# A change to a kernel

A Trainium2 kernel in Tile. Each change is traced through the code before it is run; then its result is given, and at the end why.

## The inputs

From the reference program:

~~~python
D_MODEL = 2048
BATCH = 1
SEQ = 256
DEPTH = 2
N_REC = DEPTH // 2
N_ATTN = DEPTH - N_REC
LRU_WIDTH = D_MODEL
LRU_BLOCKS = 8
LRU_BLOCK_W = LRU_WIDTH // LRU_BLOCKS
CONV_WIDTH = 4
LRU_C = 8.0
HEAD_DIM = 64
N_HEADS = D_MODEL // HEAD_DIM
N_KV_HEADS = N_HEADS // 8
GROUP = N_HEADS // N_KV_HEADS
WINDOW = 128
BLOCK = 128
D_FF = ((8 * D_MODEL // 3 + 255) // 256) * 256
NORM_EPS = 1e-6
NEG_INF = -1e30
kernel_name = "yoco_rglru_swa_sink_hybrid"
_drawn_inputs = setup_inputs
def setup_inputs(seed: int = 0) -> dict:
    key = jax.random.key(seed)
    ks = jax.random.split(key, 24)
    f32 = jnp.float32
    def nrm(k, shape, fan_in):
        return jax.random.normal(k, shape, f32) * (fan_in ** -0.5)
    def gain(k, shape):
        return 1.0 + 0.02 * jax.random.normal(k, shape, f32)
    def bias(k, shape):
        return 0.01 * jax.random.normal(k, shape, f32)
    a8 = jax.random.uniform(ks[13], (N_REC, LRU_WIDTH), f32, 0.9, 0.999)
    s_lam = a8 ** (1.0 / LRU_C)
    lru_lambda = jnp.log(s_lam) - jnp.log1p(-s_lam)
    return {
        "x": jax.random.normal(ks[0], (BATCH, SEQ, D_MODEL), f32),
        "norm1_g": gain(ks[1], (DEPTH, D_MODEL)),
        "norm2_g": gain(ks[2], (DEPTH, D_MODEL)),
        "ffn_w_in": nrm(ks[3], (DEPTH, D_MODEL, 2 * D_FF), D_MODEL),
        "ffn_w_out": nrm(ks[4], (DEPTH, D_FF, D_MODEL), D_FF),
        "lru_w_in": nrm(ks[5], (N_REC, D_MODEL, 2 * LRU_WIDTH), D_MODEL),
        "lru_conv_w": nrm(ks[6], (N_REC, CONV_WIDTH, LRU_WIDTH), CONV_WIDTH),
        "lru_conv_b": bias(ks[7], (N_REC, LRU_WIDTH)),
        "lru_w_rg": nrm(ks[8], (N_REC, LRU_BLOCKS, LRU_BLOCK_W, LRU_BLOCK_W), LRU_BLOCK_W),
        "lru_b_rg": bias(ks[9], (N_REC, LRU_WIDTH)),
        "lru_w_ig": nrm(ks[10], (N_REC, LRU_BLOCKS, LRU_BLOCK_W, LRU_BLOCK_W), LRU_BLOCK_W),
        "lru_b_ig": bias(ks[11], (N_REC, LRU_WIDTH)),
        "lru_lambda": lru_lambda,
        "lru_w_out": nrm(ks[12], (N_REC, LRU_WIDTH, D_MODEL), LRU_WIDTH),
        "kv_norm_g": gain(ks[14], (D_MODEL,)),
        "w_kv": nrm(ks[15], (D_MODEL, 2 * N_KV_HEADS * HEAD_DIM), D_MODEL),
        "k_norm_g": gain(ks[16], (HEAD_DIM,)),
        "w_q": nrm(ks[17], (N_ATTN, D_MODEL, N_HEADS * HEAD_DIM), D_MODEL),
        "q_norm_g": gain(ks[18], (N_ATTN, HEAD_DIM)),
        "sinks": 0.5 * jax.random.normal(ks[19], (N_ATTN, N_HEADS), f32),
        "w_o": nrm(ks[20], (N_ATTN, N_HEADS * HEAD_DIM, D_MODEL), N_HEADS * HEAD_DIM),
    }
def setup_inputs(seed=0):
    import zlib
    import numpy as np
    out = dict(_drawn_inputs(seed))
    spreads = {}
    factors = {'norm1_g': 4.498,
     'norm2_g': 2.81,
     'lru_b_rg': 8.0,
     'lru_b_ig': 8.0,
     'kv_norm_g': 8.0,
     'k_norm_g': 8.0,
     'q_norm_g': 8.0,
     'sinks': 33.924}
    for name, (base, spread) in spreads.items():
        noise = np.random.default_rng([zlib.crc32(name.encode()), seed]).standard_normal(out[name].shape)
        drawn = base * np.exp(spread * noise) if base else spread * noise
        out[name] = __import__('jax').numpy.asarray(drawn.astype(out[name].dtype))
    for name, factor in factors.items():
        out[name] = (out[name] * factor).astype(out[name].dtype)
    return out
~~~

## The kernel

This version passes the check below. Parts that the changes do not touch are left out, as marked.

~~~python
import math
from collections import deque
from contextlib import ExitStack
import numpy as np
import concourse.bacc as bacc
import concourse.bass as bass
import concourse.tile as tile
from concourse import mybir
from concourse.bass_utils import run_bass_kernel_spmd
F32 = mybir.dt.float32
F32R = mybir.dt.float32r
AF = mybir.ActivationFunctionType
ALU = mybir.AluOpType
P = 128
D = 2048
T = 256
DFF = 5632
ND = D // P
NH = DFF // P
HD = 64
EPS = 1e-6
NEG = -1e30
GK = math.sqrt(2.0 / math.pi)
C_N1A, C_N2A, C_N1B, C_N2B, C_KVG = 0, 16, 32, 48, 64
C_CW, C_CB, C_BR, C_BI, C_LAM = 80, 144, 160, 176, 192
C_GK, C_GQ, C_SINK = 208, 209, 210
NPAR = 210 + 64
K_ONE, K_BLK, K_SEL0, K_SEL1, K_ID = 0, 128, 256, 384, 512
K_HS, K_MASK = 640, 642
NCON = 642 + 384
PAD = 152 + 32
class Val:
    def __init__(self, ap=None):
        self.ap = ap
        self.ready = False
class Trunk:
    LD = 4
    LC = 3
    ORDER = "x0 x1 x2 g0 x3 g1 y0 g2 g3 y1 g4 g5 y2 g6 g7 y3"
    NORM0 = 11
    NORM = 6
    MISC = 4
    SPARE = 500.0
    LATER = (740.0, 900.0, 1000.0)
    DEBT = 2500.0
    SYNC = (0, 1, 2)
    PLAIN = 4
    FAST = tuple(range(4, 21, 2))
    PAIRS = (0, 1, 2, 4, 5, 6, 7)
    EVEN = (0, 4)
    OWED = 9000.0
    BUSY = 780.0
    WORK = 37
    NEAR = 7
    MORE = 2800.0
    WARM = 30
    DVE_TICK = 640.0
    ACT_TICK = 800.0
    def __init__(self, ctx, tc, dram):
        self.tc, self.nc, self.d = tc, tc.nc, dram
        nc = self.nc
        const = ctx.enter_context(tc.tile_pool(name="const", bufs=1))
        psum = ctx.enter_context(tc.tile_pool(name="psum", bufs=1, space=bass.MemoryType.PSUM))
        self.par = const.tile([P, NPAR], F32, name="par")
        self.con = const.tile([P, NCON], F32, name="con")
        self.cc = const.tile([P, 32], F32, name="cc")
        self.rstd = [const.tile([P, T + 2], F32, name=f"rstd{i}") for i in range(2)]
        self.nm, self.nt = (const.tile([P, T + 2], F32, name=n) for n in ("nm", "nt"))
        self.r2 = const.tile([P, 2], F32, name="r2")
        self.rrs = [const.tile([P, 48], F32, name=f"rr{i}") for i in range(2)]
        self.zero = const.tile([P, P + T], F32R, name="zero")
        const.tile([P, PAD], F32, name="pad")
        self.raw = [const.tile([P, 1024], F32, name=f"raw{i}") for i in range(4)]
        self.hi = [const.tile([P, 1024], F32R, name=f"hi{i}") for i in range(4)]
        self.lo = [const.tile([P, 1024], F32R, name=f"lo{i}") for i in range(4)]
        self.tmps = deque(const.tile([P, T], F32, name=f"t{i}") for i in range(4))
        self.halves = deque(const.tile([P, T], F32, name=f"h{i}") for i in range(4))
        self.sq = deque(const.tile([P, T], F32, name=f"sq{i}") for i in range(3))
        self.acc = self.sq.popleft()
        self.whole = [deque((i, 0) for i in range(self.NEAR, self.WORK)), deque((i, 0) for i in range(self.NEAR))]
        self.stamp = 0
        self.tick = -2 * self.LD
        self.keep = False
        self.part = {(d, n): deque() for d in (F32, F32R) for n in (False, True)}
        self.spool = const
        for i in range(self.WORK):
            if i == self.NEAR:
                const.tile([P, 16], F32, name="step")
            const.tile([P, 4 * T], F32, tag=f"s{i}", name=f"s{i}")
        self.held = {}
        self.x, self.xt = [None] * 4, [None] * 4
        for i in range(4):
            self.place(i)
        self.dram = ctx.enter_context(tc.tile_pool(name="dram", bufs=1, space=bass.MemoryType.DRAM))
        self.away = {}
        self.sets = [[psum.tile([P, 512], F32, name=f"b{4 * i + j}") for j in range(4)] for i in range(2)]
        self.banks = deque(b for q in self.sets for b in q)
        self.misc = 0
        self.started = False
        self.jobs = []
        self.mixed = {}
        self.pend = deque()
        self.bg = deque()
        self.dve = 0.0
        self.act = 0.0
    def _n(self, ap):
        n = 1
        for s in ap.shape[1:]:
            n *= s
        return n
    def a(self, out, in_, func=AF.Copy, **kw):
        self.act += 100 + 0.833 * self._n(out)
        self.nc.scalar.activation(out, in_, func, **kw)
    def pe(self, ns):
        self.dve -= ns
        self.act -= ns
    def tt(self, out, a, b, op):
        self.dve += 69 + 1.042 * self._n(out)
        self.nc.vector.tensor_tensor(out, a, b, op)
    def stt(self, out, a, s, b, op0, op1):
        self.dve += 69 + 1.042 * self._n(out)
        self.nc.vector.scalar_tensor_tensor(out, a, s, b, op0, op1)
    def ts(self, out, a, s1, s2, op0, op1=None):
        self.dve += 69 + 0.6 * self._n(out)
        if op1 is None:
            self.nc.vector.tensor_scalar(out, a, s1, None, op0)
        else:
            self.nc.vector.tensor_scalar(out, a, s1, s2, op0, op1)
    def rcp(self, out, a):
        self.dve += 69 + 8.4 * self._n(out)
        self.nc.vector.reciprocal(out, a)
    def pool(self, dt, near):
        a, b = self.whole
        if near:
            return b or a
        if dt == F32 and a and b and not self.keep:
            return a if a[0][1] <= b[0][1] else b
        return a or b
    def double(self, dt=F32R, near=False):
        i, _ = self.pool(dt, near).popleft()
        s = self.spool.tile([P, 4 * T], dt, tag=f"s{i}", name=f"s{i}")
        self.held[id(s)] = (i, s)
        return s
    def place(self, i):
        n, _ = self.whole[0].pop() if self.tick < 0 else self.whole[1].popleft()
        s = self.spool.tile([P, 4 * T], F32, tag=f"s{n}", name=f"s{n}")
        self.held[id(s)] = (n, s)
        self.xt[i], self.x[i] = s, s[:, :].rearrange("p (f t) -> p f t", t=T)
    def park(self, i):
        self.away[i] = self.dram.tile([P, 4 * T], F32, name=f"away{self.tick}_{i}")
        self.nc.sync.dma_start(self.away[i][:, :], self.xt[i][:, :])
        self.free(self.xt[i])
    def fetch(self, i):
        self.place(i)
        self.nc.sync.dma_start(self.xt[i][:, :], self.away[i][:, :])
    def back(self, i):
        self.whole[i < self.NEAR].append((i, self.stamp))
    def halved(self, s):
        i, _ = self.held.pop(id(s))
        rec = {"i": i, "tile": s, "free": set()}
        out = []
        for h in range(2):
            v = s[:, 2 * T * h:2 * T * h + 2 * T]
            self.held[id(v)] = (rec, h, v)
            out.append(v)
        return out
    def slot(self, dt=F32R, near=False):
        part = self.part[dt, near]
        q = self.pool(dt, near)
        if part and (not q or part[0][2] <= q[0][1]):
            rec, h, _ = part.popleft()
            rec["free"].discard(h)
            v = rec["tile"][:, 2 * T * h:2 * T * h + 2 * T]
            self.held[id(v)] = (rec, h, v)
            return v
        at = q[0][1]
        a, b = self.halved(self.double(dt, near))
        rec = self.held.pop(id(b))[0]
        rec["near"] = near
        rec["free"].add(1)
        part.appendleft((rec, 1, at))
        return a
    def room_for(self, dt=F32R):
        return len(self.part[dt, False]) + 2 * self.spare()
    def spare(self):
        return sum(map(len, self.whole))
    def free(self, s):
        self.stamp += 1
        rec = self.held.pop(id(s))
        if len(rec) == 2:
            self.back(rec[0])
            return
        rec, h, v = rec
        part = self.part[v.dtype, rec.get("near", False)]
        rec["free"].add(h)
        if len(rec["free"]) == 2:
            mate = next(q for q in part if q[0] is rec)
            part.remove(mate)
            self.back(rec["i"])
        else:
            part.append((rec, h, self.stamp))
    def half(self):
        if self.halves:
            return self.halves.popleft()
        s = self.slot(F32)
        h = s[:, 0:T]
        self.held[id(h)] = (s, h)
        return h
    def free_half(self, h):
        if id(h) in self.held:
            self.free(self.held.pop(id(h))[0])
        else:
            self.halves.append(h)
    def t(self):
        b = self.tmps.popleft()
        self.tmps.append(b)
        return b
    def bank(self):
        return self.banks.popleft()
    def bank4(self):
        for q in self.sets:
            if all(any(b is c for c in self.banks) for b in q):
                for b in q:
                    self.drop(b)
                self.sets.remove(q)
                self.sets.append(q)
                return list(q)
        return [self.bank() for _ in range(4)]
    def drop(self, b):
        self.banks = deque(c for c in self.banks if c is not b)
    def free_bank(self, b):
        self.banks.append(b)
    def room(self):
        return self.misc < self.MISC and self.banks
    def mbank(self):
        self.misc += 1
        return self.banks.popleft()
    def free_mbank(self, b):
        self.misc -= 1
        self.banks.append(b)
    def spawn(self, gen):
        self.bg.append([self.tick, gen])
    def _step(self, task):
        try:
            w = next(task[1])
            if w:
                task[0] = self.tick + w
            return True
        except StopIteration:
            self.bg.remove(task)
            return False
    def run_bg(self):
        self.dve = min(max(self.dve - self.DVE_TICK, -self.SPARE), self.DEBT)
        self.act = min(max(self.act - self.ACT_TICK, -self.SPARE), self.DEBT)
        while self.dve < self.DVE_TICK and self.act < self.ACT_TICK:
            task = next((t for t in self.bg if t[0] <= self.tick), None)
            if task is None:
                break
            self._step(task)
    def half_tick(self):
        self.run_bg()
        self.tick += 1
    def need(self, v):
        while not v.ready:
            for task in list(self.bg):
                self._step(task)
                if v.ready:
                    break
        return v.ap
    def drain(self):
        while self.bg:
            for task in list(self.bg):
                self._step(task)
    def load(self, i):
        dma = self.nc.sync.dma_start
        raw, src = self.raw[i % 4], self.jobs[i][0]
        if i == 0:
            self.nc.scalar.dma_start(self.x[0][:, 0:2, :], self.d["x"][:, 0:2, :])
            self.nc.scalar.dma_start(self.par, self.d["par"])
            for h in range(2):
                dma(raw[:, 512 * h:512 * h + 512], src[:, 512 * h:512 * h + 512])
            dma(self.x[0][:, 2:4, :], self.d["x"][:, 2:4, :])
        else:
            dma(raw, src)
            if i < 4:
                dma(self.x[i], self.d["x"][:, 4 * i:4 * i + 4, :])
        if i == 4:
            dma(self.con, self.d["con"])
    def split(self, i):
        raw, hi, lo = self.raw[i % 4], self.hi[i % 4], self.lo[i % 4]
        if self.jobs[i][2]:
            self.mix(i, raw, hi, lo)
            return
        n = 512 if i == 0 else 1024
        for c in range(0, 1024, n):
            q = slice(c, c + n)
            self.nc.scalar.activation(hi[:, q], raw[:, q], AF.Copy)
            self.nc.vector.tensor_tensor(lo[:, q], raw[:, q], hi[:, q].bitcast(F32), ALU.subtract)
    def mix(self, i, raw, hi, lo):
        act, tt = self.nc.scalar.activation, self.nc.vector.tensor_tensor
        d = self.double(F32, True)
        near = self.jobs[i][2] == 1
        mh, ml = self.double(near=near), self.double(near=near)
        two = lambda ap: ap.rearrange("p (a c) -> p a c", c=T)
        q = slice(T, 4 * T)
        act(hi[:, q], raw[:, q], AF.Copy)
        tt(two(d[:, 0:2 * T]), two(raw[:, T:3 * T]), raw[:, 0:T].unsqueeze(1).to_broadcast([P, 2, T]), ALU.subtract)
        tt(d[:, 2 * T:3 * T], raw[:, 2 * T:3 * T], d[:, 0:T], ALU.add)
        tt(d[:, 3 * T:4 * T], raw[:, 3 * T:4 * T], d[:, 2 * T:3 * T], ALU.subtract)
        act(mh[:, :], d[:, :], AF.Copy)
        tt(lo[:, q], raw[:, q], hi[:, q].bitcast(F32), ALU.subtract)
        self.mark = tt(ml[:, :], d[:, :], mh[:, :].bitcast(F32), ALU.subtract)
        self.free(d)
        self.mixed[i] = (mh, ml)
        self.dve += self.MORE
    def stream(self):
        n = len(self.jobs)
        for i in range(-self.LD, n):
            self.tick = 2 * i
            if i + self.LD < n:
                self.load(i + self.LD)
            if 0 <= i + self.LC < n:
                self.split(i + self.LC)
            if i >= 0:
                self.at = i
                self.jobs[i][1](self.hi[i % 4], self.lo[i % 4])
            else:
                self.half_tick()
            self.run_bg()
        self.drain()
    PARTS = {"h": (1, 0, 2 * T), "a": (1, 0, T), "b": (1, T, 2 * T), "l": (0, 0, T)}
    def products(self, todo, ps, hi, lo, x2, begun, last):
        for n, (k, f, p) in enumerate(todo):
            if 2 * n in (len(todo), len(todo) + 1):
                self.half_tick()
            high, c0, c1 = self.PARTS[p]
            w = (hi if high else lo)[:, k * 512 + f * P:k * 512 + f * P + P]
            self.nc.tensor.matmul(ps[f][:, 0:c1 - c0], w, x2[k][:, c0:c1], start=f not in begun,
                                  stop=last and all(q[1] != f for q in todo[n + 1:]))
            begun.add(f)
    def group(self, src, nk, xs, done, last=False, sync=(), four=False, pre=None):
        st = {}
        both = [(k, f) for k in range(2) for f in range(4)]
        for c in range(nk // 2):
            def mm(hi, lo, c=c):
                if c == 0:
                    st["ps"] = self.bank4() if four else [self.bank() for _ in range(4)]
                    st["begun"] = set()
                if c == pre:
                    self.flush()
                x2 = [self.need(xs[2 * c + kt]) for kt in range(2)]
                if not self.started:
                    self.started = True
                    todo = [(k, f, p) for k in range(2) for q in ("ab", "l") for f in range(4) for p in q]
                elif c == nk // 2 - 1:
                    todo = [(k, f, p) for f in range(4) for k in range(2) for p in "abl"]
                else:
                    run = [(0, 0), (1, 0), (0, 1)] if c in sync else []
                    todo = [(k, f, p) for k, f in both if (k, f) not in run for p in "ab"]
                    at = sync.index(c) if run else 0
                    todo[at:at] = [(k, f, "h") for k, f in run]
                    todo += [(k, f, "l") for k, f in both]
                self.products(todo, st["ps"], hi, lo, x2, st["begun"], c == nk // 2 - 1)
                if last:
                    for q in x2:
                        self.free(q)
                if c == nk // 2 - 1:
                    done([(p, bool(sync) and f < 2) for f, p in enumerate(st["ps"])])
            self.jobs.append((src(c), mm, False))
    def pull(self, bank, o=None, r=None):
        ps, two = bank
        o = self.half() if o is None else o
        if two:
            t = self.t()
            self.a(t, ps[:, T:2 * T])
            self.tt(o, ps[:, 0:T], t, ALU.add)
            if r is not None:
                self.tt(o, o, r, ALU.mult)
        elif r is not None:
            self.tt(o, ps[:, 0:T], r, ALU.mult)
        else:
            self.a(o, ps[:, 0:T])
        self.free_bank(ps)
        return o
    def split_act(self, s, src):
        self.a(s[:, 0:T], src)
        self.tt(s[:, T:2 * T], src, s[:, 0:T].bitcast(F32), ALU.subtract)
    def gained(self, k, gains):
        xt = self.x[k // 4][:, k % 4, :]
        for col, vals in gains:
            g = self.par[:, col + k:col + k + 1]
            s = self.slot()
            self.a(s[:, 0:T], xt, scale=g)
            self.stt(s[:, T:2 * T], xt, g, s[:, 0:T].bitcast(F32), ALU.mult, ALU.subtract)
            vals[k].ap = s
            vals[k].ready = True
    def prep_tile(self, k, gains):
        self.gained(k, gains)
        yield
        yield from self.squares(k)
    def squares(self, k):
        xt = self.x[k // 4][:, k % 4, :]
        sq = self.sq.popleft()
        self.sq.append(sq)
        if k == 0:
            self.a(self.acc, xt, AF.Square)
        else:
            self.a(sq, xt, AF.Square)
            self.tt(self.acc, self.acc, sq, ALU.add)
        yield
    def rsqrt(self, y, m, t, log=False):
        if log:
            self.a(t, m, AF.Ln)
            self.a(y, t, AF.Exp, scale=-0.5)
        else:
            self.a(t, m, AF.Sqrt)
            self.rcp(y, t)
        self.tt(t, y, y, ALU.mult)
        self.tt(t, t, m, ALU.mult)
        self.ts(t, t, -0.5, 1.5, ALU.mult, ALU.add)
        self.tt(y, y, t, ALU.mult)
    def norm(self, r, wait=NORM):
        nc = self.nc
        yield wait
        while not self.room():
            yield 1
        ps = self.mbank()
        one = self.con[:, K_ONE:K_ONE + P]
        nc.tensor.matmul(ps[:, 0:T], one, self.acc, start=True, stop=True)
        for b in range(2):
            nc.tensor.matmul(ps[:, T + b:T + b + 1], self.acc[:, b * P:(b + 1) * P],
                             self.con[:, K_ONE:K_ONE + 1], start=True, stop=True)
        yield 1
        y = self.rstd[r]
        m, t = self.nm, self.nt
        self.ts(m, ps[:, 0:T + 2], 1.0 / D, EPS, ALU.mult, ALU.add)
        self.free_mbank(ps)
        self.rsqrt(y, m, t)
        self.rv[r].ready = True
    def residual(self, g, ps, gains, r, out=None):
        for f in range(4):
            xt = self.x[g][:, f, :]
            p, two = ps[f]
            self.tt(xt, xt, p[:, 0:T], ALU.add)
            if two:
                t = self.t()
                self.a(t, p[:, T:2 * T])
                self.tt(xt, xt, t, ALU.add)
            self.free_bank(p)
            if out is not None:
                self.nc.sync.dma_start(out[:, 4 * g + f, :], xt)
        if out is not None:
            return
        def task():
            for f in range(4):
                yield from self.prep_tile(4 * g + f, gains)
            if g == 3:
                yield from self.norm(r)
        self.spawn(task())
    def project(self, w, nk, xs, gains, r, out=None):
        for g in range(4):
            def done(ps, g=g):
                self.residual(g, ps, gains, r, out)
            self.group(lambda c, g=g: w[g, c], nk, xs, done, g == 3, () if out is not None and g == 3 else self.SYNC)
    def fast_group(self, src, xn, mx, g, done, final):
        nc = self.nc
        st = {"begun": set()}
        def put(h, x, w, n=1):
            b = h // 2
            nc.tensor.matmul(st["ps"][b][:, h % 2 * T:(h % 2 + n) * T], x, w, start=b not in st["begun"], stop=True,
                             skip_group_check=True)
            st["begun"].add(b)
        def plain(c, hi, lo):
            x2 = [self.need(xn[2 * c + kt]) for kt in range(2)]
            wide = []
            for kt in range(2):
                for i in range(2):
                    xh, xl = (x2[kt][:, q * T + i * P:q * T + i * P + P] for q in range(2))
                    for x, w in ((xh, hi), (xl, hi), (xh, lo)):
                        wide.append((2 - 2 * i, x, w[:, kt * 2 * T:kt * 2 * T + 2 * T]))
            todo = [(h + e, x, w[:, e * T:e * T + T]) for h, x, w in wide for e in range(2)]
            for k, t in enumerate(todo):
                if k == len(todo) // 2:
                    self.half_tick()
                put(*t)
        def fast(c, hi, lo):
# ... lines 487 to 508 left out
            def mm(hi, lo, c=c):
                if c == 0:
                    st["ps"] = self.bank4()
                if c == self.EVEN[1]:
                    self.flush()
                (fast if c in self.PAIRS else plain)(c, hi, lo)
                if c == 7:
                    done(st["ps"])
            self.jobs.append((src(c), mm, (c in self.PAIRS) + (c in self.EVEN)))
    def flush(self):
        while self.pend:
            self.pend.popleft()()
    def ffn(self, l, xs, r, gains, rn, col, out=None):
# ... lines 522 to 528 left out
        def normed():
            while not self.rv[r].ready:
                yield 1
            rs = self.rstd[r][:, 0:T]
            for p in range(8):
                while self.spare() < 4:
                    yield 1
                n, d = self.slot(F32), self.double()
# ... lines 537 to 566 left out
        def split():
            for p in range(NH // 2):
                while not raws[p].ready:
                    yield 1
                while self.spare() < 2:
                    yield 1
                s, d = raws[p].ap, self.double()
                v = d[:, :].rearrange("p (a b c) -> p a b c", a=2, b=2)
                self.a(v[:, :, 0, :], two(s))
                with self.tc.issue_after(self.mark.ins):
                    self.tt(v[:, :, 1, :], two(s), v[:, :, 0, :].bitcast(F32), ALU.subtract)
                self.free(s)
                for j, q in enumerate(self.halved(d)):
                    hid[2 * p + j].ap = q
                    hid[2 * p + j].ready = True
                yield
        def raw(g, s):
            raws[g].ap = s
            raws[g].ready = True
        for g in range(NH // 2):
            def start(ps, g=g):
# ... lines 588 to 590 left out
                def task():
                    while not self.rv[r].ready:
                        yield 1
                    while not self.room_for(F32):
                        yield 1
                    s = self.slot(F32)
# ... lines 597 to 645 left out
                def turn():
                    p = self.mbank()
                    for j in range(2):
                        for i in range(2):
                            nc.tensor.transpose(p[:, j * T + i * P:j * T + i * P + P],
                                                h[:, (1 - i) * T + j * P:(1 - i) * T + j * P + P],
                                                self.con[:, K_ID:K_ID + P])
                    s = self.slot(F32)
                    self.a(s, p)
                    self.free_mbank(p)
                    self.free(h)
                    raw(g, s)
# ... lines 658 to 667 left out
                def begin():
                    self.spawn(normed())
                    self.DEBT = self.OWED
                    self.usual, self.DVE_TICK = self.DVE_TICK, self.BUSY
                    self.keep = True
# ... lines 673 to 675 left out
        def end():
            self.DEBT = Trunk.DEBT
            self.DVE_TICK = self.usual
            self.keep = False
# ... lines 680 to 682 left out
    def with_(self, job, first):
        src, mm, fast = job
        def both(hi, lo):
            first()
            mm(hi, lo)
        return src, both, fast
# ... lines 689 to 708 left out
    def scaled(self, o, bank):
        if self.rv[0].ready:
            self.pull(bank, o, self.rstd[0][:, 0:T])
        else:
            self.late.append(o)
            self.pull(bank, o)
    def rescale(self):
        while not self.rv[0].ready:
            yield 1
        for o in self.late:
            self.tt(o, o, self.rstd[0][:, 0:T], ALU.mult)
            yield
        self.late = []
    def lru(self, gains, rn):
# ... lines 723 to 793 left out
        def recur(v):
            A = lambda s: s[:, 0:T]
            B = lambda s: s[:, T:2 * T]
# ... lines 797 to 823 left out
        def y_group(g):
            def done(ps):
# ... lines 826 to 830 left out
                def task():
# ... lines 832 to 843 left out
                    for f in range(4):
                        s, o = th[f]
                        k = 4 * g + f
                        self.stt(o, o, 1.0, v[f], ALU.add, ALU.mult)
                        while not hs[k].ready:
                            yield 1
                        h = hs[k].ap[:, 0:T]
# ... lines 851 to 867 left out
    def kv(self, xs, r, gains):
# ... lines 869 to 874 left out
        def done(ps):
# ... lines 876 to 879 left out
            def task():
                while not self.rv[r].ready:
                    yield 1
                rs = self.rstd[r][:, 0:T]
# ... lines 884 to 894 left out
                for j in range(2):
                    while not self.room():
                        yield 1
                    p2.append(self.mbank())
# ... lines 899 to 902 left out
                for j in range(2):
                    A, B = (sl[j][:, h * T:(h + 1) * T] for h in range(2))
# ... lines 905 to 912 left out
                for h in range(4):
                    while not self.room():
                        yield 1
                    p = self.mbank()
# ... lines 917 to 945 left out
                    def more():
                        for k in range(ND):
                            self.gained(k, gains)
                            yield
# ... lines 950 to 966 left out
                        nc.tensor.matmul(o, xh, wh, start=k == 0, stop=False)
                        nc.tensor.matmul(o, xh, wl, start=False, stop=False)
                        nc.tensor.matmul(o, xl, wh, start=False, stop=k == ND - 1)
                for q in x2:
                    self.free(q)
                if c == 7:
                    done(ps)
            self.jobs.append((w[c], mm, False))
    def attn(self, xs, r, gains, rn):
        nc, con, par = self.nc, self.con, self.par
        w = self.d["w_q"]
        at = [Val() for _ in range(ND)]
        r2 = self.r2
        self.pairs = 0
        one = con[:, K_ID:K_ID + P]
        blocks = ((0, 0, P), (1, P, 3 * P))
        def head_pair(k, qt, rr):
            yield 1
            while not (self.kd[k // 4].ready and self.v[0].ready and self.v[1].ready):
                yield 1
            kd, f = self.kd[k // 4].ap, k % 4
            sm = self.half()
            mx, nm, es, den = (sm[:, 4 * i:4 * i + 4] for i in range(4))
            ps, sc = [], []
            for hh in range(2):
                while not self.room():
                    yield 1
                ps.append(self.mbank())
            for hh in range(2):
                for b, c0, c1 in blocks:
                    w = qt[:, hh * T + b * P:hh * T + b * P + P]
                    for j in range(2):
                        nc.tensor.matmul(ps[hh][:, c0:c1], w, kd[j][:, 0:c1 - c0], start=j == 0, stop=j == 1)
            self.pe(520)
            yield 1
            for hh in range(2):
                while not self.room_for(F32):
                    yield 1
                s = self.slot(F32)
                sc.append(s)
                for b, c0, c1 in blocks:
                    i = b * 2 + hh
                    self.dve += 69 + 1.042 * (c1 - c0)
                    nc.vector.tensor_tensor_reduce(
                        s[:, c0:c1], ps[hh][:, c0:c1], con[:, K_MASK + c0:K_MASK + c1],
                        rr[:, b * 8 + f * 2 + hh:b * 8 + f * 2 + hh + 1],
                        par[:, C_SINK + 4 * k + hh:C_SINK + 4 * k + hh + 1], ALU.add, ALU.max,
                        accum_out=mx[:, i:i + 1])
                yield
            for p in ps:
                self.free_mbank(p)
            self.free(qt)
            self.ts(nm, mx, -1.0, None, ALU.mult)
            self.tt(es, par[:, C_SINK + 4 * k:C_SINK + 4 * k + 4], mx, ALU.subtract)
            self.a(es, es, AF.Exp)
            for hh in range(2):
                for b, c0, c1 in blocks:
                    i = b * 2 + hh
                    o = sc[hh][:, c0:c1]
                    self.a(o, o, AF.Exp, bias=nm[:, i:i + 1], accum_out=den[:, i:i + 1])
                yield
            self.tt(den, den, es, ALU.add)
            self.rcp(den, den)
            for hh in range(2):
                for b, c0, c1 in blocks:
                    i = b * 2 + hh
                    o = sc[hh][:, c0:c1]
                    self.ts(o, o, den[:, i:i + 1], None, ALU.mult)
                yield
            self.free_half(sm)
            yield 2
            ps, pT = [], []
            for hh in range(2):
                while not self.room():
                    yield 1
                p = self.mbank()
                for j in range(3):
                    nc.tensor.transpose(p[:, j * P:(j + 1) * P], sc[hh][:, j * P:(j + 1) * P], one)
                ps.append(p)
                self.pe(400)
            yield 1
            for hh in range(2):
                s = self.slot(F32)
                pT.append(s)
                self.a(s[:, 0:384], ps[hh][:, 0:384])
                self.free_mbank(ps[hh])
                self.free(sc[hh])
                yield
            yield 2
            while not self.room():
                yield 1
            p = self.mbank()
            c = (k // 4) * HD
            v0, v1 = (q.ap[:, c:c + HD] for q in self.v)
            for c0, c1, o0, vb in ((0, P, 0, v0), (P, T, P, v0), (T, 3 * P, P, v1)):
                for hh in range(2):
                    nc.tensor.matmul(p[HD * hh:HD * hh + HD, o0:o0 + P], vb, pT[hh][:, c0:c1],
                                     start=c0 < T, stop=c0 != P)
            for t in pT:
                self.free(t)
            self.pe(650)
            yield 1
            s = self.slot()
            self.split_act(s, p[:, 0:T])
            self.free_mbank(p)
            at[k].ap = s
            at[k].ready = True
            self.pairs += 1
            if self.pairs == ND:
                for q in self.kvs:
                    self.free(q)
            yield
        def finish(g, ps):
            cut = lambda ap, c: ap.rearrange("p (h c) -> p h c", c=c)
            qs = {}
            for u in range(2):
                for b in range(2):
                    while self.room_for() < 2:
                        yield 1
                    s = self.slot()
                    qs[u, b] = s
                    v, o = cut(s[:, :], P), cut(ps[b][:, u * T:u * T + T], HD)
                    self.a(v[:, :, 0:HD], o)
                    self.tt(v[:, :, HD:P], o, v[:, :, 0:HD].bitcast(F32), ALU.subtract)
                    yield
            rr, m, t = (self.rrs[g % 2][:, 16 * i:16 * i + 16] for i in range(3))
            for b in range(2):
                s = self.slot(F32)
                self.a(s[:, :], ps[b][:, :], AF.Square)
                self.dve += 69 + 1.042 * 512
                nc.vector.tensor_reduce(m[:, 8 * b:8 * b + 8], cut(s[:, :], HD), mybir.AxisListType.X, ALU.add)
                self.free(s)
                self.free_bank(ps[b])
                yield
            while not self.rv[r].ready:
                yield 1
            rt = self.rstd[r][:, T:T + 2]
            if g == 0:
                self.stt(r2, rt, 1.0 / HD, rt, ALU.mult, ALU.mult)
            for b in range(2):
                self.ts(m[:, 8 * b:8 * b + 8], m[:, 8 * b:8 * b + 8], r2[:, b:b + 1], EPS, ALU.mult, ALU.add)
            self.rsqrt(rr, m, t, True)
            for b in range(2):
                self.ts(rr[:, 8 * b:8 * b + 8], rr[:, 8 * b:8 * b + 8], rt[:, b:b + 1],
                        1.0 / math.sqrt(HD), ALU.mult, ALU.mult)
            yield 1
            for f in range(4):
                while not self.room():
                    yield 1
                p = self.mbank()
                for hh in range(2):
                    for b in range(2):
                        i, c = f % 2 * 2 + hh, hh * T + b * P
                        nc.tensor.transpose(p[:, c:c + P], qs[f // 2, b][:, i * P:i * P + P].bitcast(F32), one)
                self.pe(440)
                yield 1
                while not self.room_for():
                    yield 1
                qt = self.slot()
                self.a(qt[:, :], p[:, :])
                self.free_mbank(p)
                if f % 2:
                    for b in range(2):
                        self.free(qs[f // 2, b])
                self.spawn(head_pair(4 * g + f, qt, rr))
                yield 2
        def queries(g, c):
            st = self.qst
            def mm(hi, lo):
                if c == 0:
                    st[g] = [self.bank() for _ in range(2)]
                x2 = [self.need(xs[2 * c + kt]) for kt in range(2)]
                for kt in range(2):
                    wh, wl = (q[:, kt * 512:kt * 512 + 512] for q in (hi, lo))
                    for b in range(2):
                        xh, xl = (x2[kt][:, i * T + b * P:i * T + b * P + P] for i in range(2))
                        for x, q in ((xh, wh), (xl, wh), (xh, wl)):
                            nc.tensor.matmul(st[g][b][:, :], x, q, start=c + kt == 0 and x is xh and q is wh,
                                             stop=c == 7 and kt == 1 and q is wl)
                    if kt == 0:
                        self.half_tick()
                if g == 3:
                    for q in x2:
                        self.free(q)
                if c == 7:
                    self.spawn(finish(g, st[g]))
            self.jobs.append((w[g, c], mm, False))
        self.qst = {}
        for g in range(4):
            for c in range(8):
                queries(g, c)
        self.project(self.d["w_o"], ND, at, gains, rn)
    def run(self):
        nc, d = self.nc, self.d
        self.rv = {i: Val() for i in range(4)}
        self.rstd = {0: self.rstd[0], 1: self.rstd[1], 2: self.rstd[0], 3: self.rstd[1]}
        vals = lambda: [Val() for _ in range(ND)]
        self.xs0, x1, xk, x2, x3 = (vals() for _ in range(5))
        def first():
            for k in range(ND):
                self.gained(k, [(C_N1A, self.xs0)])
                yield 2 * (k == 1)
            for k in range(ND):
                yield from self.squares(k)
            yield from self.norm(0, self.NORM0)
            self.decay()
        self.spawn(first())
        nc.vector.memset(self.zero[:, :].bitcast(F32), 0.0)
        p = self.bank()
        for _ in range(self.WARM):
            nc.tensor.matmul(p[:, 0:T], self.zero[:, 0:P], self.zero[:, P:P + T], start=True, stop=True)
        self.free_bank(p)
        self.lru([(C_N2A, x1)], 1)
        self.ffn(0, x1, 1, [(C_KVG, xk)], 2, C_N2A)
        self.kv(xk, 2, [(C_N1B, x2)])
        self.attn(x2, 2, [(C_N2B, x3)], 3)
        self.ffn(1, x3, 3, None, None, C_N2B, d["out"])
        self.stream()
def tiles(w):
    k, f = w.shape
    w = np.asarray(w).reshape(k // 256, 2, P, f // 512, 512)
    return np.ascontiguousarray(w.transpose(3, 0, 2, 1, 4)).reshape(f // 512, k // 256, P, 1024)
def feat(v):
    return v.reshape(-1, P).T
def constants():
    i = np.arange(P)
    con = np.zeros((P, NCON), np.float32)
    con[:, K_ONE:K_ONE + P] = 1.0
    con[:, K_BLK:K_BLK + P] = (i[:, None] // HD) == (i[None, :] // HD)
    con[:, K_SEL0:K_SEL0 + P] = i[:, None] == (i[None, :] % HD)
    con[:, K_SEL1:K_SEL1 + P] = i[:, None] == (HD + i[None, :] % HD)
    con[:, K_ID:K_ID + P] = np.eye(P)
    con[:, K_HS:K_HS + 2] = (i[:, None] // HD) == np.arange(2)[None, :]
    own = np.where(i[None, :] <= i[:, None], 0.0, NEG)
    prev = np.where(i[None, :] > i[:, None], 0.0, NEG)
    con[:, K_MASK:K_MASK + 384] = np.concatenate([own, prev, own], axis=1)
    return con
def kernel(x, norm1_g, norm2_g, ffn_w_in, ffn_w_out, lru_w_in, lru_conv_w, lru_conv_b,
           lru_w_rg, lru_b_rg, lru_w_ig, lru_b_ig, lru_lambda, lru_w_out,
           kv_norm_g, w_kv, k_norm_g, w_q, q_norm_g, sinks, w_o):
    arr = {}
    arr["x"] = np.ascontiguousarray(np.asarray(x)[0].T.reshape(ND, P, T).transpose(1, 0, 2))
    par = [feat(norm1_g[0]), feat(norm2_g[0]), feat(norm1_g[1]), feat(norm2_g[1]), feat(kv_norm_g)]
    par += [feat(lru_conv_w[0][j]) for j in range(4)]
    par += [feat(lru_conv_b[0]), feat(lru_b_rg[0]), feat(lru_b_ig[0]), feat(lru_lambda[0])]
    par += [np.tile(k_norm_g, 2)[:, None], np.tile(q_norm_g[0], 2)[:, None]]
    sk = np.asarray(sinks)[0].reshape(16, 1, 2)
    par += [np.tile(np.tile(sk, (1, 2, 1)).reshape(1, 64), (P, 1))]
    arr["par"] = np.ascontiguousarray(np.concatenate([np.asarray(p) for p in par], axis=1))
    arr["con"] = constants()
    arr["lru_in"] = tiles(lru_w_in[0])
    g = np.stack([np.asarray(lru_w_rg)[0], np.asarray(lru_w_ig)[0]], axis=1)
    arr["gate"] = np.ascontiguousarray(g.reshape(8, 2, 2, P, 256).transpose(0, 3, 1, 2, 4)).reshape(8, P, 1024)
    arr["lru_out"] = tiles(lru_w_out[0])
    arr["kv"] = tiles(w_kv)[0]
    arr["w_q"] = tiles(w_q[0])
    arr["w_o"] = tiles(w_o[0])
    for l in range(2):
        wi = np.asarray(ffn_w_in)[l].reshape(D, 2, NH // 2, 2 * P)[:, ::-1].transpose(0, 2, 1, 3).reshape(D, 2 * DFF)
        arr[f"ffn_in{l}"] = tiles(wi)
        arr[f"ffn_out{l}"] = tiles(ffn_w_out[l])
    nc = bacc.Bacc("TRN2", target_bir_lowering=False, num_devices=1, dynamic_dma_scratch_size=2048)
    dram = {n: nc.dram_tensor(f"in_{n}", v.shape, F32, kind="ExternalInput").ap() for n, v in arr.items()}
    dram["out"] = nc.dram_tensor("out_y", (P, ND, T), F32, kind="ExternalOutput").ap()
    with tile.TileContext(nc) as tc:
        with ExitStack() as ctx:
            trunk = Trunk(ctx, tc, dram)
            trunk.run()
    r = run_bass_kernel_spmd(nc, [{f"in_{n}": v for n, v in arr.items()}], core_ids=[0])
    y = r.results[0]["out_y"]
    return np.ascontiguousarray(y.transpose(1, 0, 2).reshape(1, D, T).transpose(0, 2, 1))
~~~

## The check

Each version is built for the chip and then run in the instruction-level simulator with its race detector on. The run must end, and the outputs must be finite and agree with the reference within bounds. A version can fail by a data race, a semaphore race, a deadlock, NaN or inf, wrong values, a read of memory that it has not written, or a refusal by the build. The simulator fills memory that was never written with NaN and refuses most reads of bytes that still belong to an earlier tile. Tile gives a tile its slot at its first write; tiles of one tag take their slots in the order in which the code first writes them, while other ready work may be reordered; a deadlock over slots is found when the kernel is built. The race detector takes semaphore waits and drains, with what follows from them, as order. Queue order serves between TensorE's matmuls and transposes, except in the row-tile case below; on another engine it does not order a compute instruction's write after an earlier compute instruction's read, whatever the distance. It also counts as data races, when nothing orders them, two engines on one PSUM bank and 32-partition quadrant, reads included; two matmuls from different row tiles of one tiling mode into one bank and quadrant; and two Pool instructions in which different Q7 cores both read or both write the same 16 partitions, the cores being counted from each operand's start partition. A wait on an engine's compute instruction covers its earlier compute instructions. Most reads of SBUF or PSUM bytes last written under another tensor's name are refused, padding included.

## Change 1, to the kernel above

~~~diff
--- before.py
+++ after.py
@@ -38,6 +38,7 @@
     LC = 3
     ORDER = "x0 x1 x2 g0 x3 g1 y0 g2 g3 y1 g4 g5 y2 g6 g7 y3"
     NORM0 = 11
+    XLOAD = {2: 1, 5: 2, 7: 3}
     NORM = 6
     MISC = 4
     SPARE = 500.0
@@ -282,8 +283,9 @@
             dma(self.x[0][:, 2:4, :], self.d["x"][:, 2:4, :])
         else:
             dma(raw, src)
-            if i < 4:
-                dma(self.x[i], self.d["x"][:, 4 * i:4 * i + 4, :])
+            if i in self.XLOAD:
+                n = self.XLOAD[i]
+                dma(self.x[n], self.d["x"][:, 4 * n:4 * n + 4, :])
         if i == 4:
             dma(self.con, self.d["con"])
     def split(self, i):
~~~

### Trace

1. The diff has two hunks.
 - Hunk 1 adds the class constant `XLOAD = {2: 1, 5: 2, 7: 3}`. It maps a load index to an x tile and allocates nothing.
 - Hunk 2, in `load`, replaces `if i < 4: dma(self.x[i], ...)` by a load of `self.x[n]` at indices 2, 5 and 7. It touches x tiles 1 to 3 (each [128, 4, 256] F32), their source slices and the sync queue.

2. Shapes and indices: n is 1, 2, 3, and `self.d["x"][:, 4 * n:4 * n + 4, :]` covers feature tiles 4-7, 8-11 and 12-15. Tile 0 stays under `i == 0`. Each x tile is still written once, with the same shape, so the operands are legal. What changes is the position of the writes in program order.

3. When is each load emitted? `stream` starts at i = -4 with `self.tick = 2 * i` and calls `load(i + 4)`.
 - load(0): i = -4, tick -8.
 - load(1): i = -3, tick -6.
 - load(2): i = -2, tick -4.
 - load(5): i = 1, tick 2.
 - load(7): i = 3, tick 6.

 Previously x1, x2 and x3 came at ticks -6, -4 and -2. They now come at -4, 2 and 6.

4. Who reads x1 first? `first()` is spawned in `run` before `lru`, with start tick -8. For k = 0..15 it calls `gained(k, ...)`, which reads `self.x[k // 4][:, k % 4, :]` with an activation and an `stt`. It has no wait on a load: neither a `Val` nor a tick tied to `XLOAD`. Its only delay is `yield 2 * (k == 1)`. So `run_bg` alone sets its pace.

5. Cost per `gained`: act 100 + 0.833·256 = 313.2, dve 69 + 1.042·256 = 335.8. `run_bg` first subtracts 640 and 800 with a floor of -500, then steps while dve < 640 and act < 800. `split` issues its instructions straight on `nc` and charges nothing.

6. Trip i = -4. `half_tick` calls `run_bg`, and both counters go to -500.
 - k = 0 gives dve -164, act -187.
 - k = 1 gives dve 172, act 126, and the task is put off to tick -6.
 - The second `run_bg`, at tick -7, finds `first` not due.

 Both steps read x0, which load(0) wrote.

7. Trip i = -3, tick -6. load(1) now issues only `dma(raw, src)`, since 1 is not a key of `XLOAD`. After `split(0)`, `half_tick` runs `run_bg` with dve and act at -500.
 - k = 2: dve -164.
 - k = 3: dve 172, act 126.
 - Both are under their limits, so k = 4 runs and reads `self.x[1]`. This leaves dve 507, act 440.
 - k = 5 follows, to dve 843, and the loop stops.
 - The second `run_bg`, at tick -5, starts from dve 203, act -47 and runs k = 6 and k = 7.

 All four steps read x1.

8. Has anything else written x1 by then? `place(1)` in `__init__` only makes the tile through `spool.tile` and a rearranged view, with no memset and no DMA. The sole writer is the DMA of load(2), at tick -4, after these reads in program order. Tile derives its dependencies from that order, so the DMA would wait on the reads rather than the reads on the DMA. The tile has had no write, hence no slot, when k = 4 reads it.

9. Could tasks spawned in `lru`, partly left out, use up the budget and delay k = 4? They stand behind `first` in `bg`, and `next(...)` takes the first due task, so at tick -6 `first` is served ahead of them. They could only run at ticks -8 and -7 once `first` is put off, and what they charge there is not printed. Even a delay past tick -4 leaves x2 exposed: k = 8 would have to be held until tick 2. From steps 5 to 7 the pace is about two tiles per `run_bg`, so k = 8 falls at tick -4 and k = 12 at tick -2, long before loads 5 and 7.

10. Does demand from the matmuls excuse it? `need` only steps the tasks further forward and never holds them back. The later dates of `XLOAD` match the chunks' demand for x (chunk 2 for x1, chunk 4 for x2), but not the eager `first`.

11. Weighing: the space is unchanged and no semaphore is written by hand. The certain fault is `gained(4)` reading x1 before any write to it, repeated for x2 and x3. Since the read precedes the write in the program, it is an unwritten read rather than a race or an overwritten value. NaN would follow only if that read were let through. The forecast is a read of memory never written.

Verdict before the run: it reads memory that it has not written, or goes out of bounds (chance of passing: 3 in 100).

### Result

The version read memory that it had not written, or went out of bounds.

~~~text
RuntimeError: Attempt to read data for sbuf tensor s35_135 (id: 41) accessed memory that's uninitialized
~~~

## Trying a fix

Steps 4, 7 and 8 found this fault: `place(0)` and `place(1)` pop 36 and 35, so `s35_135` is x1, read by `gained(4)` before load(2). A repair can hold `first()`, its only early reader, until each tile's load is issued, x2 and x3 included.

~~~diff
--- before.py
+++ after.py
@@ -82,4 +82,5 @@
         self.stamp = 0
         self.tick = -2 * self.LD
+        self.loaded = 1
         self.keep = False
         self.part = {(d, n): deque() for d in (F32, F32R) for n in (False, True)}
@@ -287,4 +288,5 @@
                 n = self.XLOAD[i]
                 dma(self.x[n], self.d["x"][:, 4 * n:4 * n + 4, :])
+                self.loaded = n + 1
         if i == 4:
             dma(self.con, self.d["con"])
@@ -1167,4 +1169,6 @@
         def first():
             for k in range(ND):
+                while self.loaded <= k // 4:
+                    yield 1
                 self.gained(k, [(C_N1A, self.xs0)])
                 yield 2 * (k == 1)
~~~

Every read of x1 to x3 in `first()` now follows its DMA in the program, and `squares` comes later still. `need` should not spin: chunks 2, 4 and 6 ask at ticks 8, 14 and 18, after loads at -4, 2 and 6. The new risk is the later norm and `decay()`, about tick 27. `scaled` defers unready scaling, but the left-out users in `lru` are unseen. No space is added, so a pass is likely. Chance of passing: 83 in 100.

The patched version passed the check.

The run confirms that the hold on `self.loaded` closes the fault and that no deadlock followed; the patched version was not run on a chip. It is a cure: each load now precedes its tile's reads in the program. It gives up the early `gained` work on x2 and x3, holds x1's until tick -4, and delays `squares`. "its only early reader", the chunk ticks and "about tick 27" lean on left-out lines of `lru`.

## Why change 1 failed

Rule, from the code and the message: a read must follow, in program order, the write that fills its bytes. Tile orders a later DMA after the read and supplies no earlier write. In the first kernel, `if i < 4:` put x1's load ahead of that tick's tasks. A chip (not run) would be harmed: the scaled copies would be made from whatever lay in SBUF.

The trace in hindsight. The forecast was right. Steps 5 to 8 decided it: 313.2 and 335.8 per tile recount correctly, and put k = 4 at tick -6 against a load at tick -4.

Step 8, "The sole writer is the DMA of load(2)", is false: `residual` later writes the x tiles with `self.tt(xt, xt, p[:, 0:T], ALU.add)`. The DMA is the first writer. Step 2's "still written once" errs the same way.

Step 4's "So `run_bg` alone sets its pace" is too strong: `need` steps the tasks as well, as step 10 says. No job calls it before tick 0, so the forecast stands.

Step 5 says `split` "charges nothing", but its `mix` path adds `self.MORE`, 2800; only the plain path is free.

Step 9 speaks of left-out lines of `lru` and says so; the result settles its doubt for x1. The failing run stopped before it showed anything of x2 and x3; the patched version guards them through `k // 4`.

To carry over. When a load is moved later in a kernel whose background tasks are paced by an engine budget, compare the tick that emits the load with the tick at which the eager reader runs, and look for an explicit wait between the two.
